# A change to a kernel

A Trainium2 kernel in raw Bass. Each change is traced through the code before it is run; then its result is given, and at the end why.

## The inputs

From the reference program:

~~~python
D_MODEL = 1024
BATCH = 1
SEQ = 256
DEPTH = 2
CHUNK = 64
HEAD_DIM = 64
A_HEADS = 8
A_WIDTH = A_HEADS * HEAD_DIM
A_LEFT_CHUNKS = 8
A_BAND = (A_LEFT_CHUNKS + 1) * CHUNK
REL_CLIP = 256
POOL_WINDOWS = (2, 4, 8, 16)
POOL_GROUPS = 4
POOL_GROUP_DIM = 128
B_WIDTH = POOL_GROUPS * POOL_GROUP_DIM
C_HEADS = 4
C_QK_WIDTH = C_HEADS * 2 * HEAD_DIM
C_V_DIM = 2 * HEAD_DIM
C_WIDTH = C_HEADS * C_V_DIM
Q_BLOCK = 128
ROPE_THETA = 500000.0
ROPE_DIM = HEAD_DIM // 4
N_BRANCH = 3
IN_SIZES = [A_WIDTH] * 3 + [B_WIDTH] + [C_QK_WIDTH] * 2 + [C_WIDTH] + [D_MODEL] * N_BRANCH
D_IN = sum(IN_SIZES)
N_EXPERTS = 64
TOP_K = 8
N_GROUPS = 8
TOPK_GROUPS = 4
EXPERT_DIM = 256
ROUTED_SCALE = 2.5
DISPATCH_BLOCK = 128
DN_ALPHA = (2 * DEPTH) ** 0.25
DN_BETA = (8 * DEPTH) ** -0.25
LN_EPS = 1e-5
RMS_EPS = 1e-5
kernel_name = "hybrid_chunk_causal_moe_trunk"
_drawn_inputs = setup_inputs
def setup_inputs(seed: int = 0) -> dict:
    key = jax.random.key(seed)
    ks = jax.random.split(key, 24)
    L, D, E, F = DEPTH, D_MODEL, N_EXPERTS, EXPERT_DIM
    def nrm(k, shape, scale):
        return jax.random.normal(k, shape, jnp.float32) * scale
    return {
        "x": nrm(ks[0], (BATCH, SEQ, D), 1.0),
        "w_in": nrm(ks[1], (L, D, D_IN), D ** -0.5),
        "rel_bias": nrm(ks[2], (L, A_HEADS, 2 * REL_CLIP + 1), 0.2),
        "pool_w": nrm(ks[3], (L, POOL_GROUPS, POOL_GROUP_DIM, POOL_GROUP_DIM), POOL_GROUP_DIM ** -0.5),
        "pool_scale": 1.0 + nrm(ks[4], (L, B_WIDTH), 0.05),
        "lambda_q1": nrm(ks[5], (L, HEAD_DIM), 0.1),
        "lambda_k1": nrm(ks[6], (L, HEAD_DIM), 0.1),
        "lambda_q2": nrm(ks[7], (L, HEAD_DIM), 0.1),
        "lambda_k2": nrm(ks[8], (L, HEAD_DIM), 0.1),
        "subln_g": 1.0 + nrm(ks[9], (L, C_V_DIM), 0.05),
        "w_branch_a": nrm(ks[10], (L, A_WIDTH, D), A_WIDTH ** -0.5),
        "w_branch_b": nrm(ks[11], (L, B_WIDTH, D), B_WIDTH ** -0.5),
        "w_branch_c": nrm(ks[12], (L, C_WIDTH, D), C_WIDTH ** -0.5),
        "w_out": nrm(ks[13], (L, D, D), D ** -0.5 * DN_BETA),
        "ln1_g": 1.0 + nrm(ks[14], (L, D), 0.05),
        "ln1_b": nrm(ks[15], (L, D), 0.02),
        "router_w": nrm(ks[16], (L, D, E), D ** -0.5),
        "router_bias": nrm(ks[17], (L, E), 0.01),
        "expert_w_gate_up": nrm(ks[18], (L, E, D, 2 * F), D ** -0.5),
        "expert_w_down": nrm(ks[19], (L, E, F, D), F ** -0.5 * DN_BETA),
        "shared_w_gate_up": nrm(ks[20], (L, D, 2 * F), D ** -0.5),
        "shared_w_down": nrm(ks[21], (L, F, D), F ** -0.5 * DN_BETA),
        "ln2_g": 1.0 + nrm(ks[22], (L, D), 0.05),
        "ln2_b": nrm(ks[23], (L, D), 0.02),
    }
def setup_inputs(seed=0):
    import zlib
    import numpy as np
    out = dict(_drawn_inputs(seed))
    spreads = {}
    factors = {}
    for name, (base, spread) in spreads.items():
        noise = np.random.default_rng([zlib.crc32(name.encode()), seed]).standard_normal(out[name].shape)
        drawn = base * np.exp(spread * noise) if base else spread * noise
        out[name] = __import__('jax').numpy.asarray(drawn.astype(out[name].dtype))
    for name, factor in factors.items():
        out[name] = (out[name] * factor).astype(out[name].dtype)
    return out
~~~

## The kernel

This version passes the check below. Parts that the changes do not touch are left out, as marked.

~~~python
from contextlib import ExitStack
import concourse.bass as bass
from concourse import mybir
F32 = mybir.dt.float32
F32R = mybir.dt.float32r
BF16 = mybir.dt.bfloat16
I32 = mybir.dt.int32
ALU = mybir.AluOpType
ACT = mybir.ActivationFunctionType
AX = mybir.AxisListType.X
P = 128
D = 1024
KD = D // P
S = 256
TT = S // P
L = 2
CHUNK = 64
WIDTH = 512
KW = WIDTH // P
# ... lines 20 to 22 left out
KF = FE // P
# ... lines 24 to 36 left out
ROPE_DIM = 16
# ... lines 38 to 43 left out
Z_BLOCKS = [("va", 1024), ("qa", 0), ("ka", 512), ("qc", 2048), ("kc", 2560), ("vc", 3072), ("ub", 1536),
# ... lines 45 to 48 left out
WBUFS = 3
# ... lines 50 to 55 left out
    after = {
        5: sc(0), 6: sc(1), 7: tr(0) + sc(2), 8: [("pv", 0, 0)] + tr(1) + sc(3),
        9: [("pv", 1, 0)] + tr(2) + [("rope", 0, 0), ("rope", 0, 1)],
        10: [("pv", 2, 0)] + tr(3) + [("rope", 1, 0), ("rope", 1, 1)],
        11: [("pv", 3, 0)] + sc(4), 12: sc(5), 13: tr(4) + sc(6),
        14: [("pv", 4, 0)] + tr(5) + sc(7), 15: [("pv", 5, 0)] + tr(6), 16: [("pv", 6, 0)] + tr(7),
# ... lines 62 to 91 left out
CHUNKS = []
# ... lines 93 to 95 left out
NC = len(CHUNKS)
CHUNK_AT = {c: n for n, c in enumerate(CHUNKS)}
LAST_TASK = [("z", 2 * b + h, 0) if kind == "z" else ("branch", b, 2 * h + 1) for kind, b, h in CHUNKS if kind != "out"]
AFTER_TASK = {task: n + WBUFS for n, task in enumerate(LAST_TASK) if n + WBUFS < NC}
def low_tasks():
    at = {}
    for task, n in AFTER_TASK.items():
        first = INDEX[task]
        last = first
        while last + 1 < NT and PLAN[last + 1][0] not in ("z", "branch", "xt"):
            last += 1
        inside = [PLAN[k] for k in range(first, last + 1) if PLAN[k][0] == "scores" and PLAN[k][2] == 1]
        long = [PLAN[k] for k in range(first, last + 1) if PLAN[k] == ("rms", 0, 0)]
        at[inside[0] if inside else long[0] if long else PLAN[last]] = n
# ... lines 110 to 112 left out
BLOCK_OF_Z = {b: n for n, (kind, b) in enumerate(BLOCKS) if kind == "z"}
BLOCK_OF = {(kind, b): n for n, (kind, b) in enumerate(BLOCKS) if kind != "z"}
def build(nc, x, w_in, rel_bias, pool_w, pool_scale, lambda_q1, lambda_k1, lambda_q2, lambda_k2, subln_g,
# ... lines 116 to 118 left out
    with ExitStack() as ctx:
        def sb(name, shape, dt=F32):
            return ctx.enter_context(nc.sbuf_tensor(name, shape, dt))
        def sem(name):
            return ctx.enter_context(nc.semaphore(name))
        ring_w = sb("ring_w", [P, 2, 4096])
        x_tok = sb("x_tok", [P, TT, D])
        cst = sb("cst", [P, CONST_COLS - P])
        ln_gb = sb("ln_gb", [P, 2, D])
        pool_w_sb = sb("pool_w_sb", [P, KW, P])
        pool_s_sb = sb("pool_s_sb", [P, L, KW])
        subln_sb = sb("subln_sb", [P, L])
        router_sb = sb("router_sb", [P, KD, NE])
        rbias_sb = sb("rbias_sb", [P, L, NE])
# ... lines 133 to 136 left out
        nlam = sb("nlam", [P, L])
        lam_sum = sb("lam_sum", [P, L, 2])
        neg_max = sb("neg_max", [P, 2, 4])
        sums = sb("sums", [P, 2, 4])
        recips = sb("recips", [P, 2, 4])
        stats = sb("stats", [P, 2, 6])
# ... lines 143 to 148 stand in the diff
        wsum = sb("wsum", [P, TT])
        count_f = sb("count_f", [P, 1])
        over = sb("over", [P, ROUNDS - 1])
        count_i = sb("count_i", [P, L], I32)
# ... lines 153 to 158 left out
        xe_odd = sb("xe_odd", [P, KD, 4 * USED])
        onehot_t = sb("onehot_t", [P, S], F32R)
# ... lines 161 to 166 left out
        KB = 1024
        place = region("weights_region", 48 * KB)
        gu_a = place("gu_a", 0, [P, 2, KD, 2 * FE])
        dn_a = place("dn_a", 32 * KB, [P, 2, KF, D])
        w_hi = [place(f"w_hi{n}", 16 * n * KB, [P, KD, S], F32R) for n in range(WBUFS)]
        w_lo = [place(f"w_lo{n}", (16 * n + 8) * KB, [P, KD, S], F32R) for n in range(WBUFS)]
        place = region("x_region", 16 * KB)
        x_hi = place("x_hi", 0, [P, KD, S], F32R)
        x_lo = place("x_lo", 8 * KB, [P, KD, S], F32R)
        x_t = place("x_t", 0, [P, KD, S])
# ... lines 177 to 201 left out
        gu_b = view(0, 2, KD, 2 * FE)
        dn_b = view(8192, 2, KF, D)
        xg_hi, xg_lo = [nc.alloc_sbuf_tensor_at(name, [P, TT, KD, P], F32R, offset=arena_at + 4 * at)
                        for name, at in (("xg_hi", 12288), ("xg_lo", 14336))]
        xe_t = [view(16384, KD, 4 * USED), xe_odd[:]]
        y_hi = nc.alloc_sbuf_tensor_at("y_hi", [P, D], F32R, offset=arena_at + 4 * 18432)
        y_lo = nc.alloc_sbuf_tensor_at("y_lo", [P, D], F32R, offset=arena_at + 4 * 19456)
        gu = [gu_a[:], gu_b, ring_w[:].rearrange("p e (k n) -> p e k n", k=KD)]
        dn = [dn_a[:], dn_b, dn_c[:]]
        qa_t, ka_t, va = view(0, KW, S), view(1024, KW, S), view(2048, TT, WIDTH)
        qc_t, kc_t, vc = view(3072, KW, S), view(4096, KW, S), view(5120, TT, WIDTH)
        ub_t = view(6144, KW, S)
        probs = [view(7168, 4, S), view(8192, 4, S)]
        probs_t = view(9216, 4, 2, P)
        yc_t, mixed, pooled = view(11264, KW, S), view(12288, KW, S), view(13312, KW, S)
        bias_rev = view(14336, 8, S)
        yb_t = view(2048, KW, S)
        sig = view(0, KD, S)
        merged = view(18432, KD, S)
        merged_hi, merged_lo = x_hi, x_lo
        squares, rms = view(7168, KW, S), view(8192, KW, S)
        lam_in = view(12288, L, 4, CHUNK)
# ... lines 224 to 226 left out
        y_hi_of, y_lo_of = [[nc.alloc_sbuf_tensor_at(f"y{n}_{part}", [P, KW, S], F32R, offset=arena_at + 4 * at[i])
                             for n, at in zip("abc", part_at)] for i, part in enumerate(("hi", "lo"))]
        banks = [ctx.enter_context(nc.psum_tensor(f"bank{n}", [P, 512], F32)) for n in range(8)]
        acc = [[banks[2 * t + h] for h in range(2)] for t in range(TT)]
        bank_shared = acc[0]
        bank_gather, bank_even, bank_odd, bank_t = banks[4:8]
        def const(name):
            a, b = CONST[name]
            return cst[:, a:b]
# ... lines 236 to 242 stand in the diff
        ln_in = sem("ln_in")
        block_in = [sem("block_in0"), sem("block_in1")]
        gu_in = [sem(f"gu_in{n}") for n in range(3)]
        dn_in = [sem(f"dn_in{n}") for n in range(3)]
        out_done = sem("out_done")
        bank_ready = sem("bank_ready")
        bank_free = [sem(f"bank_free{n}") for n in range(RING)]
        setup_done = sem("setup_done")
        x_hi_ready = sem("x_hi_ready")
# ... lines 252 to 257 stand in the diff
        lam_exp = sem("lam_exp")
        bias_masked = sem("bias_masked")
        max_ready = sem("max_ready")
        exp_ready = sem("exp_ready")
# ... lines 262 to 269 left out
        merged_hi_ready = sem("merged_hi_ready")
        merged_lo_ready = sem("merged_lo_ready")
        out_chunk_done = sem("out_chunk_done")
        h_ready = sem("h_ready")
# ... lines 274 to 279 stand in the diff
        xg_lo_ready = sem("xg_lo_ready")
        gates_ready = sem("gates_ready")
        shared_up_done = sem("shared_up_done")
        sh_silu_ready = sem("sh_silu_ready")
# ... lines 284 to 298 left out
        y_hi_ready = sem("y_hi_ready")
        y_ready = sem("y_ready")
        combined = sem("combined")
        acc_done = sem("acc_done")
# ... lines 303 to 321 left out
        def chunk_in(n):
            kind, b, h = CHUNKS[n]
            if kind == "z":
                return ring_w[:, BLOCK_OF_Z[b] % 2, :].rearrange("p (k n) -> p k n", k=KD)[:, :, S * h:S * h + S]
            if kind == "out":
                return ring_w[:, BLOCK_OF[kind, b] % 2, :].rearrange("p (k n) -> p k n", k=KD)[:, KW * h:KW * h + KW, :]
            return ring_w[:, BLOCK_OF[kind, b] % 2, :].rearrange("p (k n) -> p k n", k=KW)[:, :, WIDTH * h:WIDTH * h + WIDTH]
        def chunk_part(buffers, n):
            part = buffers[n % WBUFS][:]
            return part if CHUNKS[n][0] == "z" else part.rearrange("p (k a) n -> p k (a n)", k=KW)
# ... lines 332 to 342 left out
        def norm_std(act, l, which, t):
            act.wait_ge(var_ready, TT * (2 * l + which) + t + 1)
            nc.scalar.activation(std[:, t:t + 1], mean_var[:, t, 1:2], ACT.Sqrt,
                                 bias=eps[:, 0:1]).then_inc(std_ready, 1)
        def load_ln(eng, l, which):
            g, b = ((ln1_g, ln1_b), (ln2_g, ln2_b))[which]
            eng.dma_start(ln_gb[:, 0, :], g[l].partition_broadcast(P)).then_inc(ln_in, 16)
            eng.dma_start(ln_gb[:, 1, :], b[l].partition_broadcast(P)).then_inc(ln_in, 16)
# ... lines 351 to 355 left out
        def load_params(eng, l):
            eng.dma_start(router_sb[:], router_w[l].rearrange("(p k) e -> p k e", k=KD)).then_inc(params_in, 16)
# ... lines 358 to 360 left out
        def _(sp):
            sp.dma_start(cst[:, 0:P], consts[:, 0:P]).then_inc(x_in[0], 16)
            for t in range(TT):
                sp.dma_start(x_tok[:, t, :], x[0, P * t:P * t + P, :]).then_inc(x_in[t], 16)
            def load_block(l, n):
# ... lines 366 to 369 left out
                if bl >= 0:
                    if BLOCKS[before][0] in ("z", "branch", "out"):
                        sp.wait_ge(w_lo_ready, NC * bl + CHUNK_AT[*BLOCKS[before], 1] + 1)
                    elif BLOCKS[before][0] == "shared_up":
                        sp.wait_ge(shared_up_done, 2 * (bl + 1))
                    else:
                        sp.wait_ge(shared_down, bl + 1)
                if kind == "z":
                    c = Z_BLOCKS[b][1]
# ... lines 379 to 385 stand in the diff
                    src = (w_branch_a, w_branch_b, w_branch_c)[b][l].rearrange("(k p) n -> p k n", p=P)
                elif kind == "out":
                    dst = ring_w[:, slot, :].rearrange("p (k n) -> p k n", k=KD)
                    src = w_out[l, :, 512 * b:512 * b + 512].rearrange("(k p) n -> p k n", p=P)
                elif kind == "shared_up":
                    dst = ring_w[:, slot, :]
                    src = shared_w_gate_up[l].rearrange("(p k) n -> p (k n)", k=KD)
                else:
                    dst = ring_w[:, slot, 0:KF * D].rearrange("p (k n) -> p k n", k=KF)
                    src = shared_w_down[l].rearrange("(k p) n -> p k n", p=P)
                sp.dma_start(dst, src).then_inc(block_in[slot], 16)
            def load_up(l, slot, pair, experts=(0, 2)):
# ... lines 398 to 402 left out
                sp.dma_start(gu[slot][:, a:b], expert_w_gate_up[l, bass.ds(2 * pair + a, b - a)]
                             .rearrange("e (p k) n -> p e k n", k=KD)).then_inc(gu_in[slot], 16)
            def load_down(l, slot, pair):
                sp.dma_start(dn[slot], expert_w_down[l, bass.ds(2 * pair, 2)]
                             .rearrange("e (p k) n -> p e k n", k=KF)).then_inc(dn_in[slot], 16)
            def load_after(l, slot, pair, used):
                sp.wait_ge(up_done, used)
                sp.sem_inc(loads_cleared, 1)
                load_up(l, slot, pair)
                sp.wait_ge(y_done, 2 * used)
                sp.sem_inc(loads_cleared, 1)
                load_down(l, slot, pair)
            def load_consts():
                sp.dma_start(cst[:, P:], consts[:, P:CONST["before"][0]]).then_inc(const_in, 16)
                sp.dma_start(before_in, consts[:, CONST["before"][0]:]).then_inc(const_in, 16)
            def load_smalls():
                for l in range(L):
                    for n, vec in enumerate((lambda_q1, lambda_k1, lambda_q2, lambda_k2)):
                        sp.dma_start(lam_in[:, l, n, :], vec[l].partition_broadcast(P)).then_inc(small_in, 16)
                    sp.dma_start(rbias_sb[:, l, :], router_bias[l].partition_broadcast(P)).then_inc(small_in, 16)
                    with nc.allow_non_contiguous_dma(reason="a few hundred words, once"):
                        sp.dma_start(pool_s_sb[:, l], pool_scale[l].rearrange("(g p) -> p g", p=P)).then_inc(small_in, 16)
                        sp.dma_start(subln_sb[:, l:l + 1], subln_g[l].rearrange("(p a) -> p a", a=1)).then_inc(small_in, 16)
            start = 0
            for l in range(L):
                for n in range(0 if l == 0 else 2, NB - 2):
                    load_block(l, n)
                    if (l, n) == (0, 1):
                        load_bias(sp, 0)
# ... lines 432 to 434 left out
                    if (l, n) == (0, 6):
                        load_params(sp, 0)
                    if n == 8:
                        if l:
                            sp.wait_ge(ln_done, TT * 2 * l)
                        load_ln(sp, l, 0)
                load_block(l, NB - 2)
                sp.wait_ge(merged_ready, 4 * (l + 1))
# ... lines 443 to 445 left out
                sp.wait_ge(h_ready, 2 * TT * (l + 1))
                load_up(l, 0, 0)
                load_down(l, 0, 0)
                sp.wait_ge(shared_up_done, 2 * (l + 1))
                load_up(l, 2, 2, (0, 1))
                sp.wait_ge(shared_down, l + 1)
                load_up(l, 2, 2, (1, 2))
                more = more_rounds(sp, l)
                load_down(l, 2, 2)
                with sp.Fori(0, SHORT_FROM // 3 - 1) as i:
# ... lines 456 to 459 left out
                if l + 1 < L:
                    sp.wait_ge(up_done, 2 * start + SHORT_FROM - 2)
                    for n in range(2):
                        load_block(l + 1, n)
                with sp.Fori(0, short_steps(more)) as i:
                    pair = 2 * ((i + SHORT_FROM // 2) & (HALVES - 1))
# ... lines 466 to 475 stand in the diff
                pool.wait_ge(bias_in, 16 * (l + 1))
                pool.memset(bias_rev[0:CHUNK, :, 0:CHUNK], NEG).then_inc(bias_masked, 1)
                for task in PLAN:
# ... lines 479 to 483 left out
                    W = P * (qt + 1)
                    p = probs[i % 2][:, :, 0:W]
                    pool.wait_ge(recip_ready, g + 1)
                    scale = recips[:, i % 2, :].unsqueeze(2).to_broadcast([P, 4, W])
                    ins = pool.tensor_tensor(p, p, scale, ALU.mult)
                    if branch == 0:
                        ins.then_inc(probs_ready, 1)
                    else:
# ... lines 492 to 504 stand in the diff
            def x_high(l, j):
                task = ("xt", 0, j)
                wait_task(act, l, task)
                nc.scalar.copy(x_tile(x_hi, j),
                               bank(l, task)[:].rearrange("p (c n) -> p c n", c=4)).then_inc(x_hi_ready, 1)
            start = 0
            for l in range(L):
                for task in PLAN:
# ... lines 513 to 523 left out
                    elif kind == "xt" and j < 3:
                        wait_task(act, l, task)
                        free(nc.scalar.copy(x_tile(x_t, j), b[:].rearrange("p (c n) -> p c n", c=4)), l, task)
                        if j == 1:
                            norm_std(act, l, 0, 1)
                        if j:
                            nc.scalar.copy(xg_hi[:, j - 1],
                                           x_tok[:, j - 1, :].rearrange("p (q k) -> p k q", k=KD)).then_inc(xg_hi_ready, 1)
                    elif kind == "z":
                        wait_task(act, l, task)
                        name, half = Z_BLOCKS[i // 2][0], i % 2
# ... lines 535 to 540 left out
                        elif name in ("va", "vc"):
                            ins = nc.scalar.copy((va if name == "va" else vc)[:, :, S * half:S * half + S], two)
                        else:
                            dst = {"qa": qa_t, "ka": ka_t, "qc": qc_t, "kc": kc_t, "ub": ub_t}[name]
                            ins = nc.scalar.copy(dst[:, 2 * half:2 * half + 2, :], two)
                        free(ins, l, task)
                    elif kind == "scores" and j == 1:
                        g, W = l * UNITS + i, P * (unit(i)[1] + 1)
                        act.wait_ge(max_ready, g + 1)
                        for m in range(4):
                            p = probs[i % 2][:, m, 0:W]
                            ins = nc.scalar.activation(p, p, ACT.Exp, bias=neg_max[:, i % 2, m:m + 1],
# ... lines 553 to 577 left out
                    if task in (("pool", 1, 0), ("z", 21, 0)):
# ... lines 579 to 585 left out
                        nc.scalar.copy(y_hi_of[n][:], (yb_t, yc_t)[n - 1]).then_inc(y_hi_ready_of[n], 1)
# ... lines 587 to 590 left out
                    if kind == "branch" and i == 2:
                        act.wait_ge(merged_ready, 4 * l + j + 1)
                        nc.scalar.copy(merged_hi[:, 2 * j:2 * j + 2, :],
                                       merged[:, 2 * j:2 * j + 2, :]).then_inc(merged_hi_ready, 1)
                    if task == ("branch", 2, 3):
                        act.wait_ge(out_chunk_done, l + 1)
                        split_high(l, NC - 1)
                    if task == ("branch", 2, 3):
                        norm_std(act, l, 0, 0)
                    if task == ("xt", 1, 2):
                        act.wait_ge(ln_done, TT * 2 * l + TT)
                        load_ln(act, l, 1)
                if l + 1 < L:
                    load_params(act, l + 1)
                def gather_out(m, q, half):
                    act.wait_ge(gathered, 4 * m + q + 1)
                    nc.scalar.copy(xe_t[half][:, 2 * q:2 * q + 2, :],
                                   bank_gather[:, 0:8 * USED].rearrange("p (c n) -> p c n", c=2)).then_inc(xe_ready, 1)
                def pair_step(n, odd, following=None, half=0, last=False):
                    bank_up, bank_other = (bank_even, bank_odd)[::-1 if odd else 1]
                    if last and odd and l + 1 < L:
# ... lines 612 to 614 left out
                    if last and not odd and l + 1 < L:
                        split_high(l + 1, 0)
                        split_high(l + 1, 1)
                    if following is not None:
                        for q in (2 * odd, 2 * odd + 1):
                            gather_out(following, q, half)
                    for h in range(2):
                        act.wait_ge(y_done, 2 * n + h + 1)
                        nc.scalar.copy(y_hi[:, 512 * h:512 * h + 512], (bank_other, bank_up)[h][:]).then_inc(y_hi_ready, 1)
# ... lines 624 to 636 left out
                pair_step(2 * start - 2, 0, last=True)
                pair_step(2 * start - 1, 1, last=True)
                if l + 1 < L:
                    load_bias(act, l + 1)
                norm_std(act, l, 1, 0)
# ... lines 642 to 647 stand in the diff
            steps = [0]
            def step(ins):
                ins.then_inc(dve_step, 1)
                steps[0] += 1
            def settle():
                dve.wait_ge(dve_step, steps[0])
            v = nc.vector
            v.memset(hid[:], 0.0).then_inc(hid_clear, 1)
            def setup():
# ... lines 657 to 661 left out
                              ).then_inc(setup_done, 1)
                v.memset(eps[:, 0:1], LN_EPS).then_inc(setup_done, 1)
                v.memset(slot_of[:, :, ROUNDS * NE:], -float(S)).then_inc(setup_done, 1)
# ... lines 665 to 674 stand in the diff
                dve.wait_ge(w_hi_ready, NC * l + n + 1)
                v.tensor_tensor(chunk_part(w_lo, n), chunk_in(n), chunk_part(w_hi, n).bitcast(F32),
                                ALU.subtract).then_inc(w_lo_ready, 1)
            def merged_low(l, j):
                dve.wait_ge(merged_hi_ready, 4 * l + j + 1)
                rows = slice(2 * j, 2 * j + 2)
                v.tensor_tensor(merged_lo[:, rows, :], merged[:, rows, :], merged_hi[:, rows, :].bitcast(F32),
                                ALU.subtract).then_inc(merged_lo_ready, 1)
            def lambda_sums():
                dve.wait_ge(small_in, 16 * 7 * L)
                for l in range(L):
                    step(v.tensor_tensor(lam_in[:, l, 0::2, :], lam_in[:, l, 0::2, :], lam_in[:, l, 1::2, :], ALU.mult))
                    step(v.tensor_scalar(subln_sb[:, l:l + 1], subln_sb[:, l:l + 1], 1.0 - lambda_init[l], None, ALU.mult))
                settle()
                for l in range(L):
                    ins = v.tensor_reduce(lam_sum[:, l, :], lam_in[:, l, 0::2, :], AX, ALU.add)
                    if l < L - 1:
                        step(ins)
                ins.then_inc(lam_ready, 1)
            def lambdas():
                dve.wait_ge(lam_exp, 1)
                step(v.tensor_tensor(nlam[:], lam_sum[:, :, 1], lam_sum[:, :, 0], ALU.subtract))
                settle()
                for l in range(L):
                    step(v.tensor_scalar(nlam[:, l:l + 1], nlam[:, l:l + 1], -lambda_init[l], None, ALU.add))
            def x_low(l, j):
                task = ("xt", 0, j)
                dve.wait_ge(x_hi_ready, 4 * l + j + 1)
# ... lines 703 to 711 stand in the diff
                            dve.wait_ge(acc_done, 2 * TT * l + TT * h + t + 1)
                        part = x_tok[:, t, 512 * h:512 * h + 512]
                        step(v.scalar_tensor_tensor(out=part, in0=part, scalar=ALPHA, in1=acc[t][h][:],
                                                    op0=ALU.mult, op1=ALU.add))
                        settle()
                        step(v.bn_stats(stats[:, h, :], part))
                    settle()
                    v.bn_aggr(mean_var[:, t, :], stats[:].rearrange("p a b -> p (a b)")).then_inc(var_ready, 1)
            def norm_apply(l, which, t):
                    k = 2 * l + which
                    row = x_tok[:, t, :]
                    dve.wait_ge(ln_in, 32 * (k + 1))
                    dve.wait_ge(var_ready, TT * k + t + 1)
                    step(v.scalar_tensor_tensor(out=row, in0=row, scalar=mean_var[:, t, 0:1], in1=ln_gb[:, 0, :],
                                                op0=ALU.subtract, op1=ALU.mult))
# ... lines 727 to 732 stand in the diff
                wait_evac(dve, l, ("z", 12, 0))
                wait_evac(dve, l, ("z", 13, 0))
                dve.wait_ge(rope_ready, 4 * (l + 1))
                src, dst, other = ub_t, mixed, pooled
                for level in range(4):
                    n = 1 << level
                    g = slice(level, KW)
                    step(v.tensor_tensor(dst[:, g, n:], src[:, g, n:], src[:, g, :S - n], ALU.add))
                    step(v.tensor_copy(dst[:, g, 0:n], src[:, g, 0:n]))
                    settle()
                    src, dst, other = dst, other, dst
                for g, w in enumerate(POOL_WINDOWS):
                    s = (mixed, pooled)[g % 2]
                    ramp = const("ramp")[:, 16 * g:16 * g + 16]
                    step(v.tensor_tensor(s[:, g, 0:16], s[:, g, 0:16], ramp, ALU.mult))
                settle()
                for g, w in enumerate(POOL_WINDOWS):
                    s = (mixed, pooled)[g % 2]
                    ins = v.scalar_tensor_tensor(out=mixed[:, g, :], in0=s[:, g, :], scalar=1.0 / w, in1=ub_t[:, g, :],
                                                 op0=ALU.mult, op1=ALU.subtract)
                    if g < KW - 1:
                        step(ins)
                ins.then_inc(mixed_ready, 1)
            def route(l):
                wait_evac(dve, l, ("router", 0, 0))
                step(v.tensor_scalar(score[:], score[:], 1.0, None, ALU.add))
                settle()
                step(v.reciprocal(score[:], score[:]))
                settle()
                step(v.tensor_tensor(choice[:], score[:], rbias_sb[:, l, :].unsqueeze(1).to_broadcast([P, TT, NE]),
                                     ALU.add))
                settle()
# ... lines 765 to 767 left out
                settle()
                step(v.tensor_tensor(group_s[:].rearrange("p t g -> p (t g)"), top[:, :, 0], top[:, :, 1], ALU.add))
                settle()
# ... lines 771 to 775 left out
                settle()
                flat = ties[:].rearrange("p t a b -> p t (a b)")
                step(v.tensor_tensor(flat, flat, earlier, ALU.mult))
                settle()
                step(v.tensor_tensor(beats[:], beats[:], ties[:], ALU.add))
# ... lines 781 to 826 left out
            def later_rounds(l):
# ... lines 828 to 832 left out
                v.tensor_scalar(count_i[:, l:l + 1], count_f[:], 0.0, None, ALU.add).then_inc(count_ready, 1)
# ... lines 834 to 847 left out
            for l in range(L):
                for task in PLAN:
# ... lines 850 to 869 left out
                    elif kind == "scores":
                        branch, qt, g = unit(i)
                        W = P * (qt + 1)
# ... lines 873 to 875 left out
                        if branch == 0:
# ... lines 877 to 879 left out
                            add = bias_rev[:, m:m + 3:2, 0:W][:, :, ::-1]
                        else:
                            add = const("mask")[:, S - W:S].unsqueeze(1).to_broadcast([P, 2, W])
# ... lines 883 to 901 left out
                    elif kind == "pv":
# ... lines 903 to 912 left out
                        if i == 7:
                            for k in range(4, 8):
                                wait_evac(dve, l, ("pv", k, 0))
                            v.tensor_tensor(squares, yc_t, yc_t, ALU.mult).then_inc(squares_ready, 1)
                    elif kind == "rope":
# ... lines 918 to 928 left out
                        v.tensor_tensor(raw, plain, turned, ALU.add).then_inc(rope_ready, 1)
# ... lines 930 to 936 left out
                    elif kind == "rms":
# ... lines 938 to 941 left out
                        v.scalar_tensor_tensor(out=y, in0=y, scalar=subln_sb[:, l:l + 1], in1=r, op0=ALU.mult,
                                               op1=ALU.mult).then_inc(yc_ready, 1)
                    elif kind == "branch":
# ... lines 945 to 951 left out
                        else:
                            add = pooled[:, 2 * (j % 2):2 * (j % 2) + 2, :]
# ... lines 954 to 985 left out
                    if task == ("router", 0, 0):
# ... lines 987 to 989 left out
                        v.tensor_tensor(sh_t, sh_silu, bank_shared[1][:].rearrange("p (c n) -> p c n", c=2),
                                        ALU.mult).then_inc(sh_ready, 1)
# ... lines 992 to 997 left out
                def picked(m, group, behind=True):
# ... lines 999 to 1002 left out
                    for e in range(2):
                        rows = slice(SLOTS * e, SLOTS * e + SLOTS)
                        v.tensor_reduce(gate_s[rows, :], got[rows, :, 2 * e:2 * e + 2], AX, ALU.add).then_inc(gate_s_ready, 1)
# ... lines 1006 to 1008 left out
                def pair_step(n, m, odd, combined_before, following=None):
# ... lines 1010 to 1012 left out
                    v.scalar_tensor_tensor(out=hid[:], in0=hid[:], scalar=gate_s[:, odd:odd + 1], in1=bank_up[:, FE:2 * FE],
                                           op0=ALU.mult, op1=ALU.mult).then_inc(hid_ready, 1)
                    dve.wait_ge(hid_turned, n + 1)
                    v.tensor_copy(hid_t[:], bank_up[:, 0:FE].rearrange("p (k n) -> p k n", k=KF)).then_inc(hid_t_ready, 1)
                    if combined_before is not None:
                        dve.wait_ge(combined, combined_before)
                    v.tensor_scalar(onehot_t[:], const("tokens"), token_s[:, odd:odd + 1], None, ALU.is_equal).then_inc(onehot_t_ready, 1)
                    for h in range(2):
                        dve.wait_ge(y_hi_ready, 2 * n + h + 1)
                        part = slice(512 * h, 512 * h + 512)
                        v.tensor_tensor(y_lo[:, part], (bank_other, bank_up)[h][:], y_hi[:, part].bitcast(F32),
                                        ALU.subtract).then_inc(y_ready, 1)
                    if following is not None:
# ... lines 1026 to 1041 left out
                for u in range(2):
                    n = 2 * start - 2 + u
                    pair_step(n, start - 1, u, n - l)
                    if u == 0 and l + 1 < L:
# ... lines 1046 to 1052 stand in the diff
                        x_low(l + 1, j)
                norm_apply(l, 1, 1)
        @block.tensor
        def _(pe):
            mm = nc.tensor.matmul
# ... lines 1058 to 1065 left out
            def route_tile(l, t):
                for k in range(KD):
                    if k % KW == 0:
                        wait_evac(pe, l, ("xt", 1, 2 * t + k // KW))
                    ins = mm(bank(l, ("router", 0, 0))[:, NE * t:NE * t + NE], x_t[:, k, P * t:P * t + P],
                             router_sb[:, k, :], start=(k == 0), stop=(k == KD - 1))
                return ins
            def shared_up(half, t):
                weights = slot_of_block(BLOCK_OF["shared_up", 0], KD)
                tokens = slice(P * t, P * t + P)
                for c in range(2):
                    col = FE * half + P * c
                    for k in range(KD):
                        ins = mm(bank_shared[half][:, S * c + P * t:S * c + P * t + P], weights[:, k, col:col + P],
                                 x_t[:, k, tokens], start=(k == 0), stop=(k == KD - 1))
                return ins
            def first_tile(l, u, t):
# ... lines 1083 to 1089 stand in the diff
                            if a:
# ... lines 1091 to 1096 stand in the diff
                            pe.wait_ge(w_lo_ready, NC * l + n + 1)
                        ins = mm(b[:, S * t:S * t + S], (x_hi, x_lo)[a][:, k, tokens], chunk_part((w_hi, w_lo)[w], n)[:, k, :],
                                 start=(k == 0 and a + w == 0), stop=(k == KD - 1 and (w if l == 0 else a) == 1))
                return ins
            def keep_warm(b, n, lhs, rhs):
                for _ in range(n):
                    mm(b[:, 0:rhs.shape[1]], lhs, rhs, start=True, stop=True)
            start = shorts = 0
            for l in range(L):
                for task in PLAN:
                    kind, i, j = task
                    if task == ("xt", 1, 0):
                        for wide in WIDE_LAST:
                            wait_evac(pe, l, wide)
                        for h in range(2):
                            for part, t in ((0, 0), (0, 1), (1, 0), (1, 1)) if h == 0 else ((0, 0), (1, 0), (0, 1), (1, 1)):
                                n = CHUNK_AT["out", h, part]
                                if t == 0:
                                    pe.wait_ge(w_lo_ready, NC * l + n + 1)
                                w_parts = chunk_part(w_hi, n), chunk_part(w_lo, n)
                                for kk in range(KW):
                                    k = KW * part + kk
                                    if t == h == kk % 2 == 0:
                                        pe.wait_ge(merged_lo_ready, 4 * l + k // 2 + 1)
                                    for a, w in ((0, 0), (0, 1), (1, 0)):
                                        ins = mm(acc[t][h][:], (merged_hi, merged_lo)[a][:, k, P * t:P * t + P],
                                                 w_parts[w][:, kk, :], start=(k == 0 and a + w == 0),
                                                 stop=(k == KD - 1 and a == 1))
                                if part == 1:
# ... lines 1126 to 1130 left out
                    if kind == "xt":
# ... lines 1132 to 1139 left out
                        else:
                            pe.wait_ge(ln_done, TT * (2 * l - 1 + i) + t + 1)
                        for c in range(4):
                            ins = nc.tensor.transpose(b[:, P * c:P * c + P], x_tok[:, t, 4 * (j % 2) + c::KD], ident)
# ... lines 1144 to 1148 left out
                    elif kind == "z":
                        n = CHUNK_AT["z", i // 2, i % 2]
                        hi, lo = chunk_part(w_hi, n), chunk_part(w_lo, n)
                        pe.wait_ge(w_lo_ready, NC * l + n + 1)
                        by_token = Z_BLOCKS[i // 2][0] in ("va", "vc")
                        for c in range(2):
                            cols = slice(P * c, P * c + P)
# ... lines 1156 to 1164 left out
                    elif kind == "scores":
                        branch, qt, g = unit(i)
                        W = P * (qt + 1)
# ... lines 1168 to 1218 left out
                    elif kind == "branch":
                        n = CHUNK_AT["branch", i, j // 2]
                        pe.wait_ge(w_lo_ready, NC * l + n + 1)
# ... lines 1222 to 1228 left out
                        for c in range(2):
                            cols = slice(P * (2 * (j % 2) + c), P * (2 * (j % 2) + c) + P)
# ... lines 1231 to 1237 left out
                    elif kind == "rank":
# ... lines 1239 to 1241 left out
                        mm(b[:, 0:NE], before_b[:], sel_b[:, 0, :], start=True, stop=True)
                        mm(b[:, NE:2 * NE], ones_b[:], sel_b[:, 0, :], start=True, stop=False)
                        mm(b[:, NE:2 * NE], before_b[:], sel_b[:, 1, :], start=False, stop=True)
                        mm(b[:, 2 * NE:3 * NE], ones_b[:], sel_b[:, 0, :], start=True, stop=False)
                        ins = mm(b[:, 2 * NE:3 * NE], ones_b[:], sel_b[:, 1, :], start=False, stop=True)
# ... lines 1247 to 1258 left out
                    elif kind == "router":
                        for half in range(2):
                            shared_up(half, 1).then_inc(shared_up_done, 1)
                def gather(m, q):
# ... lines 1263 to 1266 left out
                    for c in range(2):
                        k = 2 * q + c
                        for t in range(TT):
                            for part in (xg_hi, xg_lo):
                                picked = onehot[:, t, :].rearrange("p (e s) -> p e s", e=4)[:, :, 0:USED]
                                ins = mm(bank_gather[:, 4 * USED * c:4 * USED * c + 4 * USED], part[:, t, k, :], picked,
                                         start=(t == 0 and part is xg_hi), stop=(t == TT - 1 and part is xg_lo))
                    ins.then_inc(gathered, 1)
                    if q == 3:
                        pe.wait_ge(gates_ready, 2 * (m + l) + 2)
                        for u in range(2):
                            for t in range(TT):
                                ins = mm(bank_t[:, 6 * u:6 * u + 6], onehot[:, t, P * u:P * u + P], picks[:, t, u, :],
                                         start=(t == 0), stop=(t == TT - 1))
                        ins.then_inc(slots_turned, 1)
                def down_shared(t, h):
                    n = BLOCK_OF["shared_down", 0]
                    for k in range(KF):
                        ins = mm(acc[t][h][:], sh_t[:, k, P * t:P * t + P],
# ... lines 1286 to 1298 stand in the diff
                    pe.wait_ge(gu_in[slot], (32 if slot == 2 else 16) * loads)
                    if not first:
                        pe.wait_ge(y_ready, 2 * n - 1)
                    for k in range(KD):
                        if not odd and k % 2 == 0:
                            pe.wait_ge(xe_ready, 4 * m + k // 2 + 1)
                        for e in range(2):
                            c = USED * (2 * odd + e)
                            ins = mm(bank_up[SLOTS * e:SLOTS * e + USED, :], xe_t[half][:, k, c:c + USED],
                                     gu[slot][:, e, k, :], start=(k == 0), stop=(k == KD - 1))
                    ins.then_inc(up_done, 1)
                    if not last:
                        gather(m + 1, 2 * odd)
                    if not first:
                        pe.wait_ge(y_ready, 2 * n)
                        pe.wait_ge(onehot_t_ready, n)
                        combine(0)
# ... lines 1316 to 1319 left out
                    if not last:
                        gather(m + 1, 2 * odd + 1)
                    if not first:
                        combine(1).then_inc(combined, 1)
                    pe.wait_ge(hid_t_ready, n + 1)
                    pe.wait_ge(dn_in[slot], 16 * loads)
                    for h in range(2):
                        for k in range(KF):
                            for e in range(2):
                                ins = mm((bank_other, bank_up)[h][SLOTS * e:SLOTS * e + SLOTS, :],
# ... lines 1330 to 1354 left out
                        pair_step(2 * start + 4 * i + SHORT_FROM + u, 2 * i + start + SHORT_FROM // 2 + u // 2, (1 + u // 2) % 2,
                                  False, u % 2, u % 2, loads_before(l, shorts, u % 2) + 2 * i + u // 2 + IN_LONG + 1)
                shorts = shorts + short_steps(more)
                start = start + more * HALVES + HALVES
# ... lines 1359 to 1367 stand in the diff
    def put(name, value):
        a, b = CONST[name]
        c[:, a:b] = value
    p = np.arange(P)
    half = ROPE_DIM // 2
# ... lines 1373 to 1376 left out
    for base in (0, CHUNK):
        for n in range(half):
            for at in (base + n, base + half + n):
                cos[at], sin[at] = np.cos(ang[:, n]), np.sin(ang[:, n])
            rotate[base + half + n, base + n] = -1.0
            rotate[base + n, base + half + n] = 1.0
# ... lines 1383 to 1422 left out
~~~

## The check

Each version is built for the chip and then run in the instruction-level simulator with its race detector on. The run must end, and the outputs must be finite and agree with the reference within bounds. A version can fail by a data race, a semaphore race, a deadlock, NaN or inf, wrong values, a read of memory that it has not written, or a refusal by the build. The simulator fills memory that was never written with NaN and refuses most reads of bytes that still belong to an earlier tile.

## Change 1, to the kernel above

~~~diff
--- before.py
+++ after.py
@@ -143,6 +143,7 @@
         mean_var = sb("mean_var", [P, TT, 2])
         std = sb("std", [P, TT])
         rstd = sb("rstd", [P, TT])
+        shift = sb("shift", [P, 1])
         sel_b = sb("sel_b", [P, TT, NE], BF16)
         group_s = sb("group_s", [P, TT, GROUPS])
         group_r = sb("group_r", [P, TT, GROUPS])
@@ -236,7 +237,7 @@
         ident = const("ident")
         x_in = [sem(f"x_in{t}") for t in range(TT)]
         const_in = sem("const_in")
-        first_in = sem("first_in")
+        first_in = [sem(f"first_in{c}") for c in range(2)]
         small_in = sem("small_in")
         params_in = sem("params_in")
         bias_in = sem("bias_in")
@@ -252,6 +253,7 @@
         y_hi_ready_of = [sem(f"y{n}_hi_ready") for n in "abc"]
         y_lo_ready_of = [sem(f"y{n}_lo_ready") for n in "abc"]
         w_hi_ready = sem("w_hi_ready")
+        first_high_ready = sem("first_high_ready")
         first_low_ready = sem("first_low_ready")
         w_lo_ready = sem("w_lo_ready")
         lam_ready = sem("lam_ready")
@@ -274,6 +276,10 @@
         var_ready = sem("var_ready")
         std_ready = sem("std_ready")
         ln_done = sem("ln_done")
+        rstd_ready = sem("rstd_ready")
+        centred = sem("centred")
+        weighted = sem("weighted")
+        result_ready = [sem(f"result_ready{t}") for t in range(TT)]
         sel_ready = sem("sel_ready")
         count_ready = sem("count_ready")
         xg_hi_ready = sem("xg_hi_ready")
@@ -379,7 +385,8 @@
                     dst = ring_w[:, slot, :].rearrange("p (k n) -> p k n", k=KD)
                     src = w_in[l, :, c:c + WIDTH].rearrange("(p k) n -> p k n", k=KD)
                     if (l, n) == (0, 0):
-                        sp.dma_start(dst[:, :, 0:S], src[:, :, 0:S]).then_inc(first_in, 16)
+                        for c, ks in enumerate((slice(0, KW), slice(KW, KD))):
+                            sp.dma_start(dst[:, ks, 0:S], src[:, ks, 0:S]).then_inc(first_in[c], 16)
                         dst, src = dst[:, :, S:], src[:, :, S:]
                 elif kind == "branch":
                     dst = ring_w[:, slot, :].rearrange("p (k n) -> p k n", k=KW)
@@ -466,10 +473,13 @@
                     for u in range(2):
                         load_after(l, u, pair + u, 2 * (i + start) + SHORT_FROM + u - 1)
                 start = start + more * HALVES + HALVES
-            for t in range(TT):
-                sp.wait_ge(ln_done, TT * (2 * L - 1) + t + 1)
-                sp.dma_start(out[0, P * t:P * t + P, :], x_tok[:, t, :]).then_inc(out_done, 16)
-            sp.wait_ge(out_done, 16 * TT)
+            sp.wait_ge(result_ready[0], 1)
+            sp.dma_start(out[0, 0:P, :], x_tok[:, 0, :]).then_inc(out_done, 16)
+            for h in range(2):
+                cols = slice(512 * h, 512 * h + 512)
+                sp.wait_ge(result_ready[1], h + 1)
+                sp.dma_start(out[0, P:2 * P, cols], x_tok[:, 1, cols]).then_inc(out_done, 16)
+            sp.wait_ge(out_done, 16 * 3)
         @block.gpsimd
         def _(pool):
             for l in range(L):
@@ -492,13 +502,24 @@
                         ins.then_inc(scaled, 1)
                         pool.wait_ge(scaled, l * 4 + i - 3)
                         pool.tensor_tensor(p[:, 0::2, :], p[:, 0::2, :], p[:, 1::2, :], ALU.add).then_inc(probs_ready, 1)
+            row = x_tok[:, 0, :]
+            pool.wait_ge(ln_in, 32 * 2 * L)
+            pool.wait_ge(centred, 1)
+            pool.tensor_tensor(row, row, ln_gb[:, 0, :], ALU.mult).then_inc(weighted, 1)
+            pool.wait_ge(weighted, 1)
+            pool.tensor_tensor(row, row, ln_gb[:, 1, :], ALU.add).then_inc(result_ready[0], 1)
         @block.scalar
         def _(act):
             def split_high(l, n):
                 kind, b, h = CHUNKS[n]
                 block = BLOCK_OF_Z[b] if kind == "z" else BLOCK_OF[kind, b]
                 if (l, n) == (0, 0):
-                    act.wait_ge(first_in, 16)
+                    for c in range(2):
+                        ks = slice(KW * c, KW * c + KW)
+                        act.wait_ge(first_in[c], 16)
+                        nc.scalar.copy(chunk_part(w_hi, n)[:, ks, :], chunk_in(n)[:, ks, :]
+                                       ).then_inc((first_high_ready, w_hi_ready)[c], 1)
+                    return
                 elif h == 0 or (l, n) == (0, 1):
                     act.wait_ge(block_in[block % 2], 16 * (l * (NB // 2) + block // 2 + 1))
                 nc.scalar.copy(chunk_part(w_hi, n), chunk_in(n)).then_inc(w_hi_ready, 1)
@@ -642,6 +663,10 @@
                 if l + 1 < L:
                     for j in range(2):
                         x_high(l + 1, j)
+                if l == L - 1:
+                    act.wait_ge(rstd_ready, 1)
+                    nc.scalar.activation(x_tok[:, 0, :], x_tok[:, 0, :], ACT.Identity, bias=shift[:],
+                                         scale=rstd[:, 0:1]).then_inc(centred, 1)
                 norm_std(act, l, 1, 1)
         @block.vector
         def _(dve):
@@ -665,10 +690,10 @@
                 v.memset(eps[:, 1:2], RMS_EPS).then_inc(setup_done, 1)
                 dve.wait_ge(setup_done, 6)
             def first_low():
-                dve.wait_ge(w_hi_ready, 1)
                 lo, full, hi = chunk_part(w_lo, 0), chunk_in(0), chunk_part(w_hi, 0)
                 for c in range(2):
                     ks = slice(KW * c, KW * c + KW)
+                    dve.wait_ge((first_high_ready, w_hi_ready)[c], 1)
                     v.tensor_tensor(lo[:, ks, :], full[:, ks, :], hi[:, ks, :].bitcast(F32),
                                     ALU.subtract).then_inc((first_low_ready, w_lo_ready)[c], 1)
             def split_low(l, n):
@@ -703,9 +728,13 @@
                 free(v.tensor_tensor(x_tile(x_lo, j), bank(l, task)[:].rearrange("p (c n) -> p c n", c=4),
                                      x_tile(x_hi, j).bitcast(F32), ALU.subtract), l, task)
             def norm_stats(l, which, t):
-                    k = 2 * l + which
-                    row = x_tok[:, t, :]
                     for h in range(2):
+                        if (l, which, t, h) == (L - 1, 1, 1, 1):
+                            dve.wait_ge(std_ready, TT * (2 * L - 1) + 1)
+                            step(v.reciprocal(rstd[:, 0:1], std[:, 0:1]))
+                            settle()
+                            v.tensor_scalar(shift[:], mean_var[:, 0, 0:1], rstd[:, 0:1], -1.0, ALU.mult,
+                                            ALU.mult).then_inc(rstd_ready, 1)
                         if which == 0:
                             dve.wait_ge(h_ready, 2 * TT * l + TT * h + t + 1)
                         else:
@@ -727,6 +756,13 @@
                     dve.wait_ge(std_ready, TT * k + t + 1)
                     step(v.reciprocal(rstd[:, t:t + 1], std[:, t:t + 1]))
                     settle()
+                    if (l, which) == (L - 1, 1):
+                        for h in range(2):
+                            cols = slice(512 * h, 512 * h + 512)
+                            v.scalar_tensor_tensor(out=row[:, cols], in0=row[:, cols], scalar=rstd[:, t:t + 1],
+                                                   in1=ln_gb[:, 1, cols], op0=ALU.mult, op1=ALU.add
+                                                   ).then_inc(result_ready[1], 1)
+                        return
                     v.scalar_tensor_tensor(out=row, in0=row, scalar=rstd[:, t:t + 1], in1=ln_gb[:, 1, :],
                                            op0=ALU.mult, op1=ALU.add).then_inc(ln_done, 1)
             def pool_windows(l):
@@ -1046,7 +1082,8 @@
                         for c in range(WBUFS):
                             split_low(l + 1, c)
                 norm_stats(l, 1, 0)
-                norm_apply(l, 1, 0)
+                if l + 1 < L:
+                    norm_apply(l, 1, 0)
                 norm_stats(l, 1, 1)
                 if l + 1 < L:
                     for j in range(2):
@@ -1083,7 +1120,8 @@
                 n = CHUNK_AT["z", 0, u]
                 tokens = slice(P * t, P * t + P)
                 b = bank(l, ("z", u, 0))
-                pe.wait_ge(w_hi_ready, NC * l + n + 1)
+                if (l, u) != (0, 0):
+                    pe.wait_ge(w_hi_ready, NC * l + n + 1)
                 for a, w in ((0, 0), (0, 1), (1, 0)) if l else ((0, 0), (1, 0), (0, 1)):
                     for k in range(KD):
                         if k % KW == 0:
@@ -1091,6 +1129,8 @@
                                 wait_evac(pe, l, ("xt", 0, 2 * t + k // KW))
                             else:
                                 pe.wait_ge(x_hi_ready, 4 * l + 2 * t + k // KW + 1)
+                        if (l, u) == (0, 0) and a + w == 0 and k % KW == 0:
+                            pe.wait_ge((first_high_ready, w_hi_ready)[k // KW], 1)
                         if w and (l, u) == (0, 0) and k == 0:
                             pe.wait_ge(first_low_ready, 1)
                         if w and k == (KW if (l, u) == (0, 0) else 0):
@@ -1286,13 +1326,11 @@
                                  ring_w[:, n % 2, D * k + 512 * h:D * k + 512 * h + 512],
                                  start=(k == 0), stop=(k == KF - 1))
                     return ins
-                def combine(half, last=False):
+                def combine(half):
                     for t in range(TT):
                         for part in (y_hi, y_lo):
                             ins = mm(acc[t][half][:], onehot_t[:, P * t:P * t + P], part[:, 512 * half:512 * half + 512],
                                      start=False, stop=True, skip_group_check=True)
-                        if last:
-                            ins.then_inc(acc_done, 1)
                     return ins
                 def pair_step(n, m, half, first, odd, slot, loads, last=False):
                     bank_up, bank_other = (bank_even, bank_odd)[::-1 if odd else 1]
@@ -1359,9 +1397,14 @@
                 for u in range(2):
                     pair_step(2 * start - 2 + u, start - 1, 1, False, u, u, loads_before(l + 1, shorts, u), last=True)
                 pe.wait_ge(onehot_t_ready, 2 * start)
-                pe.wait_ge(y_ready, 4 * start)
-                combine(0, last=True)
-                combine(1, last=True)
+                for half in range(2):
+                    for part, ready, count in ((y_hi, y_hi_ready, 4 * start - 1 + half), (y_lo, y_ready, 4 * start - 1 + half)):
+                        pe.wait_ge(ready, count)
+                        for t in range(TT):
+                            ins = mm(acc[t][half][:], onehot_t[:, P * t:P * t + P], part[:, 512 * half:512 * half + 512],
+                                     start=False, stop=True, skip_group_check=True)
+                            if part is y_lo:
+                                ins.then_inc(acc_done, 1)
 def _constants():
     import numpy as np
     c = np.zeros((P, CONST_COLS), np.float32)
~~~

### Trace

1. Hunks in order.
 - A new tile `shift` [P,1].
 - `first_in` becomes two semaphores. New semaphores are `first_high_ready`, `rstd_ready`, `centred`, `weighted` and `result_ready[2]`.
 - The first weight DMA is split by k into 0..3 and 4..7.
 - SP's output stores become three.
 - Pool gains two `tensor_tensor` on `x_tok[:, 0, :]`.
 - `split_high(0,0)` becomes two half copies and returns.
 - ACT gains an Identity activation on tile 0 for `l == L - 1`.
 - `first_low` waits per half.
 - `norm_stats` drops `k`, `row` and gains a reciprocal and `shift`.
 - `norm_apply` finishes the last tile in two halves.
 - DVE skips `norm_apply(1,1,0)`.
 - `first_tile` on PE waits per half.
 - `combine` loses `last`, and the final combine is written out per part.

2. First weight load. `c = Z_BLOCKS[b][1]` is used in `src` before the loop variable `c` reuses the name, so `src` is right. The destinations are k 0..3 and 4..7, columns 0..255, and then `dst[:, :, S:]` covers columns 256..511. Each half has its own semaphore going to 16, so early engine completions of one DMA cannot fill the other's count.

3. `split_high(0,0)`. ACT waits `first_in[0]` 16, copies `ks` 0..3 and increments `first_high_ready`. It then waits `first_in[1]`, copies 4..7 and increments `w_hi_ready` to 1. `return` skips the whole-chunk copy, so `w_hi_ready` rises once for chunk 0, and later waits at `NC * l + n + 1` keep their meaning.

4. Who reads `w_hi` chunk 0? DVE's `first_low` waits `(first_high_ready, w_hi_ready)[c]` inside the loop, before each half. Its read of `chunk_in(0)` is covered too, because ACT had waited for that half's DMA. On PE for (l,u) = (0,0), the leading wait is gone. With a+w == 0, k=0 waits `first_high_ready` 1 and k=4 waits `w_hi_ready` 1. The layer-0 order is (0,0), (1,0), (0,1), so the x_lo pass over `w_hi` follows both waits. The w=1 pass still waits `first_low_ready` at k=0, and k=4 still has the `w_lo_ready` wait. PE reading k 0..3 while ACT writes k 4..7 touches disjoint bytes.

5. Final combine counts. ACT increments `y_hi_ready` once per (n,h), so the last n = 2·start−1 gives 4·start−1 after h=0 and 4·start after h=1. `y_ready` on DVE has the same counts. PE waits `4 * start - 1 + half` on each, so half 0 reads columns 0..511 of `y_hi` only after ACT wrote them, and `y_lo` likewise. The last wait still reaches `y_ready` 4·start, so PE's later writes to the even/odd banks remain behind the ACT and DVE reads. `onehot_t_ready` at 2·start stays in front.

6. Does `acc_done` still name the right bank? The increments come on `y_lo` matmuls in order (h0,t0), (h0,t1), (h1,t0), (h1,t1). DVE waits `2 * TT * l + TT * h + t + 1`; for l=1 these are 5, 6, 7, 8 in the same order. At 5 DVE may read bank 0 while PE writes bank 2; at 7 it reads bank 1 while PE may write bank 3. The Trainium skill states that matmuls complete in program order, so the `y_hi` term for the same bank is in before the increment. No bank is shared at any of these moments.

7. `norm_stats` names. The remaining lines use `part`, `stats`, `mean_var`, `acc`; neither `k` nor `row` appears there, and the `var_ready` count comes from the increment alone.

8. New DVE wait in `norm_stats(1,1,1)`, h=1: `std_ready` ≥ 2·3+1 = 7. Each layer raises it four times, so 7 is `norm_std(1,1,0)`. ACT issues that after its last `pair_step` and waits `var_ready` 7, which comes from `norm_stats(1,1,0)`, already issued by DVE. ACT then waits `rstd_ready` before `norm_std(1,1,1)`. DVE gives `rstd_ready` before the h=1 work and before the `bn_aggr` that gives `var_ready` 8. The cycle suspected here does not exist.

9. `stats` reuse. Formerly `norm_apply(1,1,0)`, with its `var_ready` wait, sat between the two `norm_stats`. Now tile 1's `bn_stats(stats[:, 0, :])` follows tile 0's `bn_aggr` without that wait. Can it overwrite what `bn_aggr` reads? Between them stand the `scalar_tensor_tensor` step and `settle()`, a wait on the completion of an instruction behind `bn_aggr`. The Trainium skill gives VectorE a strict FIFO queue, so `bn_aggr` is finished by then. The write to `stats` is held.

10. `shift`. `mean_var[:, 0]` reaches DVE through `var_ready` 7, ACT and `std_ready` 7. The reciprocal of `std[:, 0:1]` is stepped and settled before `tensor_scalar` reads `rstd`. The result is mean·rstd·(−1), with a pointer scalar and an fp32 immediate, and it is written before its only reader.

11. ACT Identity. scale = `rstd[:, 0:1]`, bias = `shift`: x·rstd − mean·rstd. Both [P,1] pointers are legal for ACTIVATE, and the Trainium skill lists identity among the functions in every table set. Tile 0's DVE writes and `bn_stats` reads were settled before `bn_aggr`, hence before `rstd_ready`. DVE later writes `rstd[:, 1:2]`, another column.

12. Pool. `ln_in` reaches 4 loads × 32 = 128, equal to `32 * 2 * L`. `centred` orders ACT's write before the multiply; `weighted` orders the multiply before the add, which covers the eight cores. All operands are fp32 in SBUF. The code stands after the layer loop, so it runs once. The value is (x−mean)·rstd·g + b, the same norm in another order of products.

13. Tile 1's end. The full-row subtract/multiply is stepped, `std_ready` 8 waited, reciprocal stepped, `settle()` covers both. Each half then adds beta and raises `result_ready[1]`. SP at 1 stores columns 0..511 while DVE writes 512..1023, disjoint. Both increments come from one in-order engine. `out_done` totals 48 = `16 * 3`.

14. `ln_done` loses its last two increments, taking it to 6. Printed waits: SP `TT * 2 * l` = 4, ACT `TT * 2 * l + TT` = 6, PE at most 2·2+2 = 6. SP's old waits for 7 and 8 are gone, so nothing printed waits beyond 6.

15. `shift` takes 4 bytes per partition; the SBUF total cannot be formed from what is printed. Calls to `keep_warm` are in omitted lines and are not judged.

16. No fault was found. The riskiest new access is ACT's in-place rewrite of tile 0 while DVE is still on tile 1; `act.wait_ge(rstd_ready, 1)`, behind the settled statistics, closes it. The `stats` reuse is second and is closed by `settle()`. The forecast is that the version passes.

Verdict before the run: it passes the check (chance of passing: 86 in 100).

### Result

The version passed the check.

## Why change 1 passed

A near version failed with a semaphore race:

~~~text
SemaphoreRace: Activation (I-662) waits for semaphore $103 first_in >= 16, which can be met by SP (I-86) (incremented it to 16) and also by SP (I-87) (incremented it to 32): on hardware the wait may pass after either.
~~~

From that version to this one:

~~~diff
--- before.py
+++ after.py
@@ -238,5 +238,5 @@
         x_in = [sem(f"x_in{t}") for t in range(TT)]
         const_in = sem("const_in")
-        first_in = sem("first_in")
+        first_in = [sem(f"first_in{c}") for c in range(2)]
         small_in = sem("small_in")
         params_in = sem("params_in")
@@ -386,6 +386,6 @@
                     src = w_in[l, :, c:c + WIDTH].rearrange("(p k) n -> p k n", k=KD)
                     if (l, n) == (0, 0):
-                        for ks in (slice(0, KW), slice(KW, KD)):
-                            sp.dma_start(dst[:, ks, 0:S], src[:, ks, 0:S]).then_inc(first_in, 16)
+                        for c, ks in enumerate((slice(0, KW), slice(KW, KD))):
+                            sp.dma_start(dst[:, ks, 0:S], src[:, ks, 0:S]).then_inc(first_in[c], 16)
                         dst, src = dst[:, :, S:], src[:, :, S:]
                 elif kind == "branch":
@@ -517,5 +517,5 @@
                     for c in range(2):
                         ks = slice(KW * c, KW * c + KW)
-                        act.wait_ge(first_in, 16 * c + 16)
+                        act.wait_ge(first_in[c], 16)
                         nc.scalar.copy(chunk_part(w_hi, n)[:, ks, :], chunk_in(n)[:, ks, :]
                                        ).then_inc((first_high_ready, w_hi_ready)[c], 1)
~~~

The place where the change could most easily break is the first weight load, now two DMAs that ACT consumes half by half. It holds because each DMA has its own semaphore: `first_in = [sem(f"first_in{c}") for c in range(2)]`, with `.then_inc(first_in[c], 16)` at SP and `act.wait_ge(first_in[c], 16)` before each half copy. Each wait can then be met only by the DMA that wrote the half it guards.

The near version put both DMAs on one `first_in` and waited `16 * c + 16`. The message names the wait for 16, which SP (I-86) or SP (I-87) can meet: nothing orders the completions of the two DMAs, so either may be the one that brings the count to 16. The DMA page of the Trainium skill gives the same rule: two DMAs in flight on one semaphore can fill each other's count, so it asks for one semaphore per in-flight slot. On a chip ACT could then split k 0..3 before those bytes had all landed (not run).

Downstream, `dve.wait_ge((first_high_ready, w_hi_ready)[c], 1)` and PE's matching wait keep each half's readers behind its copy.

The trace in hindsight. The forecast was right. Step 2 decided it, saying that with one semaphore per half the "early engine completions of one DMA cannot fill the other's count"; the near run shows that very fault. Recounted: `y_hi_ready` and `y_ready` waits 4·start−1 and 4·start, `acc_done` 5 to 8, `std_ready` 7, `ln_in` 128, `out_done` 48, and `ln_done` ending at 6 all agree with the printed lines. The pass settles for the checker the `stats` reuse of step 9 and the in-place rewrite of tile 0 in steps 11 and 12; it settles nothing about the chip. Step 15 left the SBUF total and the `keep_warm` calls open because their lines are left out; the build and the run closed both for the checker.

To carry over. When one DMA is split so that a consumer can start on the first part, check that each part increments its own semaphore: a threshold of 16 on a shared one does not say which of the two DMAs has landed while both are in flight.
